# A change to a kernel

A Trainium2 kernel in raw Bass. Each change is traced through the code before it is run; then its result is given, and at the end why.

## The inputs

From the reference program:

~~~python
D_MODEL = 1024
BATCH = 1
SEQ = 256
DEPTH = 2
MEM_LEN = 256
EPS = 1e-6
RW_HEAD = 64
RW_HEADS = D_MODEL // RW_HEAD
RW_DECAY_LORA = 64
RW_AAA_LORA = 64
RW_MV_LORA = 32
RW_GN_EPS = 64e-5
GDN_HEAD = 128
GDN_HEADS = D_MODEL // GDN_HEAD
GDN_CONV = 4
GDN_CHUNK = 64
MLA_HEADS = 8
MLA_HEAD = D_MODEL // MLA_HEADS
MLA_Q_RANK = 256
MLA_KV_RANK = 256
IDX_HEADS = 8
IDX_HEAD = 64
TOPK_MAX = 256
Q_BLOCK = 128
XA_HEADS = 4
XA_HEAD = D_MODEL // XA_HEADS
D_FF = 2816
N_EXPERTS = 8
TOP_K = 2
D_FF_EXPERT = 3584
N_DENSE = (DEPTH + 1) // 2
N_MOE = DEPTH // 2
A_SPLITS = (D_MODEL, D_MODEL, D_MODEL, RW_DECAY_LORA, RW_AAA_LORA)
B_SPLITS = (3 * D_MODEL, GDN_HEADS, GDN_HEADS)
C_SPLITS = (MLA_Q_RANK, MLA_KV_RANK, IDX_HEAD, IDX_HEADS)
A_IN = sum(A_SPLITS)
B_IN = sum(B_SPLITS)
C_IN = sum(C_SPLITS)
G_IN = 3 * D_MODEL
D_IN = A_IN + B_IN + C_IN + G_IN
kernel_name = 'hybrid_rwkv7_gdn_dsa_moe_block'
~~~

The reference program's inputs, by name, type and shape:

~~~text
x: float32 [1, 256, 1024]
mem: float32 [1, 256, 1024]
norm_mix: float32 [2, 1024]
w_in: float32 [2, 1024, 9944]
rw_mu: float32 [2, 3200]
rw_w0: float32 [2, 1024]
rw_w2: float32 [2, 64, 1024]
rw_a0: float32 [2, 1024]
rw_a2: float32 [2, 64, 1024]
rw_k_k: float32 [2, 1024]
rw_k_a: float32 [2, 1024]
rw_r_k: float32 [2, 16, 64]
rw_gn_g: float32 [2, 1024]
rw_gn_b: float32 [2, 1024]
rw_v0: float32 [1, 1024]
rw_v1: float32 [1, 1024, 32]
rw_v2: float32 [1, 32, 1024]
gdn_conv: float32 [2, 4, 3072]
gdn_A_log: float32 [2, 8]
gdn_dt_bias: float32 [2, 8]
gdn_norm_g: float32 [2, 128]
mla_q_norm: float32 [2, 256]
mla_w_uq: float32 [2, 256, 1024]
mla_kv_norm: float32 [2, 256]
mla_w_uk: float32 [2, 256, 8, 128]
mla_w_uv: float32 [2, 256, 8, 128]
idx_w_q: float32 [2, 256, 512]
idx_k_g: float32 [2, 64]
idx_k_b: float32 [2, 64]
w_mix_out: float32 [2, 1024, 1024]
mem_norm: float32 [1024]
norm_xattn: float32 [2, 1024]
xa_w_q: float32 [2, 1024, 1024]
xa_w_kv: float32 [2, 1024, 2048]
xa_w_o: float32 [2, 1024, 1024]
norm_ffn: float32 [2, 1024]
ffn_w_gate: float32 [1, 1024, 2816]
ffn_w_up: float32 [1, 1024, 2816]
ffn_w_down: float32 [1, 2816, 1024]
moe_router: float32 [1, 1024, 8]
moe_w_gate: float32 [1, 8, 1024, 3584]
moe_w_up: float32 [1, 8, 1024, 3584]
moe_w_down: float32 [1, 8, 3584, 1024]
final_norm: float32 [1024]
~~~

## The kernel

This version passes the check below. Parts that the changes do not touch are left out, as marked.

~~~python
import math
from contextlib import ExitStack
import numpy as np
import concourse.bass as bass
from concourse import mybir
F32 = mybir.dt.float32
ALU = mybir.AluOpType
ACT = mybir.ActivationFunctionType
AX = mybir.AxisListType
P = 128
D = 1024
T = 256
LAYERS = 2
KT = D // P
TT = T // P
EPS = 1e-6
RW_N = 64
RW_CHUNKS = T // RW_N
# ... lines 19 to 24 left out
NE = 8
A_IN, B_IN = 3 * D + 128, 3 * D + 16
C0 = A_IN + B_IN
G0 = C0 + 256 + 256 + 64 + 8
DECAY = math.exp(-0.5)
SLOT = 2048
# ... lines 31 to 37 stand in the diff
FILL, TAKEN = -3.0e38, -3.39e38
PARAMS = [("norm_mix", 8), ("mu", 25), ("w0", 8), ("a0", 8), ("k_k", 8), ("k_a", 8), ("r_k", 8),
          ("gn_g", 8), ("gn_b", 8), ("v0", 8), ("norm_xattn", 8), ("norm_ffn", 8), ("q_norm", 2),
          ("kv_norm", 2), ("gdn_norm", 1), ("kI_g", 1), ("kI_b", 1), ("mem_norm", 8), ("conv", 96),
          ("A_log", 1), ("dt_bias", 1)]
# ... lines 43 to 47 left out
CONSTS = [("ident", 128), ("ones", 128), ("blk", 128), ("maskbd", 128), ("antibd", 128),
          ("maskGA", 128), ("maskGB", 128), ("gdnmask", 256), ("level", 64 * LEVELS), ("eye2", 64),
          ("fill", 512), ("cumask", 512), ("slot", T)]
CCOL, NCONST = {}, 0
# ... lines 52 to 54 left out
def make_consts():
# ... lines 56 to 60 left out
    c = {
        "ident": s == t, "ones": np.ones((P, P)), "blk": same, "maskbd": same, "antibd": ~same,
# ... lines 63 to 70 left out
    q = i[:, None]
    k = np.arange(T)[None, :]
    c["fill"] = np.concatenate([np.where(k <= q + P * a, 0.0, FILL) for a in range(TT)], 1)
    return np.concatenate([np.asarray(c[n], np.float32).reshape(P, w) for n, w in CONSTS], 1)
SEMS = ("in_dma par_dma mem_dma wl_dma slot0 slot1 slot2 slot3 slot4 slot5 weights_used "
# ... lines 76 to 82 stand in the diff
        "ml_sq ml_ss ml_ms ml_sd ml_n kI_m kI_v kI_var kI_ms kI_sd kI_n ix_full ix_rl ix_free "
        "at_L at_max at_exp at_p at_T at_PT at_O at_Of mix_full "
        "w_hi w_lo wb_used f_hi act_f gu_full silu act_t down_full rt_full rt_d rt_e "
        "mo_xT mo_tok mo_m mo_A mo_yb mo_g0 mo_xg mo_used mo_act mo_tr mo_ah mo_al "
        "mo_gat mo_GA mo_gtr mo_GT mo_y mo_sc mo_x").split()
# ... lines 88 to 92 left out
    def inc(self, name):
        self.sent[name] = self.sent.get(name, 0) + 1
        self.latest = name
        return self.sems[name], 1
    def last(self):
        return self.sems[self.latest], self._at(self.latest, self.sent[self.latest])
    def need(self, name, k=1, spare=0, view=None):
        n = self.seen[name, view] = self.seen.get((name, view), 0) + k
        return self._at(name, n - spare) if n > spare else None
# ... lines 102 to 112 left out
def build(nc, x, mem, consts, params, w_in, w2, a2, v1, v2, w_uq, w_uk, w_uv, w_qI, w_mix, xa_q, xa_kv, xa_o,
          ff_g, ff_u, ff_d, router, me_g, me_u, me_d, final_norm, v_first, out):
    ctx = ExitStack()
    with ctx:
        def sb(name, shape):
            return ctx.enter_context(nc.sbuf_tensor(name, shape, F32))
        S = {n: ctx.enter_context(nc.semaphore(n)) for n in SEMS}
# ... lines 120 to 134 left out
        arena = sb("arena", [P, MIXF])
# ... lines 136 to 142 left out
        def area(*shape):
            nonlocal at
            v = view(arena, at, *shape)
            at += math.prod(shape)
            assert at <= MIXF
            return v
# ... lines 149 to 154 left out
        branch = rkv[:, 0:KT, :]
# ... lines 156 to 158 left out
        lora, vlo = area(T), area(T)
        vf_at = at
        ZR, BKt, Vad, GA, GB, XT = (area(4, 4, P) for _ in range(6))
        vfirst = view(arena, vf_at, KT, T)
        Ym1 = area(4, P)
# ... lines 164 to 171 stand in the diff
        at = BASE
        gt = area(10, T)
        g8, b8, ab = rkv[:, 16], rkv[:, 17], rkv[:, 18:22]
        gbt = view(arena, 22 * T, TT, 16)
        ab_at = at
# ... lines 177 to 188 left out
        HALF = (slice(0, 64), slice(64, P))
# ... lines 190 to 192 left out
        def rw_set(i, n):
            return (GA[0:64, n, :, 0:64], GB[64:P, n, :, 64:P]), XT[:, n], *RW_INV[i]
# ... lines 195 to 199 left out
        qf = branch
# ... lines 201 to 221 left out
        w_parts = [parts(FFN_SLOT) for _ in range(FFN_BUFS)]
# ... lines 223 to 238 left out
        def C(name, a=0, b=None):
            lo, w = CCOL[name]
            return cs[:, lo + a:lo + (w if b is None else b)]
        def pc(l, name, j=0):
            return par[:, l, PCOL[name] + j:PCOL[name] + j + 1]
        def b4(ap, n=4):
            return ap.unsqueeze(1).to_broadcast([ap.shape[0], n, ap.shape[1]])
        def bk(i, lo=0, w=512):
            return bank[i][:, lo:lo + w]
        def bk4(i):
            return bank[i][:, :].rearrange("p (a b) -> p a b", a=4)
        def slot_ap(s):
            return ring[:, s * SLOT:(s + 1) * SLOT]
        def beside(main, side, per=1, turns=None):
            n = 0
            for _ in main or ():
                for _ in range(per):
# ... lines 256 to 258 left out
            if side is not None and turns is None:
                for _ in side:
# ... lines 261 to 370 left out
        def _(sp):
# ... lines 372 to 440 left out
        def _(pe):
# ... lines 442 to 445 left out
            def tr(o, i_):
                return tr_(o, i_, C("ident")[0:i_.shape[0], 0:i_.shape[0]])
# ... lines 448 to 452 left out
            def chunk(slots):
                s, _ = pe_s.next(slots)
# ... lines 455 to 505 left out
            def invert(sets, corners=None):
                quarter = lambda ap, q: ap[:, 64 * q:64 * q + 64]
                if corners is not None:
                    for i, nt in enumerate(corners):
                        for k in range(4):
                            m = tr(bk(4 + i, k * P, P), nt[:, k, :])
                        m.then_inc(S["inv_V"], 1)
                for i, (nt, xt_, vu, w) in enumerate(sets):
# ... lines 514 to 516 left out
                    m.then_inc(S["inv_F"], 1)
                for i, (nt, xt_, vu, w) in enumerate(sets):
                    if corners is not None:
                        pe.wait_ge(S["inv_VU"], c.need("inv_VU"))
                    mm(bk4(4 + i)[:, :, 64:P], C("ident"), b4(C("eye2")), start=True, stop=True, skip_group_check=True)
                    for h, p_ in enumerate(HALF):
                        m = mm(bk4(4 + i)[p_, :, 0:64], C("eye2")[p_], nt[h], start=False, stop=True, skip_group_check=True)
                    m.then_inc(S["inv_V"], 1)
                for b in range(LEVELS):
                    last = b == LEVELS - 1
                    for i, (nt, xt_, vu, w) in enumerate(sets):
                        pe.wait_ge(S["inv_W"], c.need("inv_W"))
                        pe.wait_ge(S["inv_VU"], c.need("inv_VU"))
                        if not last:
                            for q in range(4):
                                for h, p_ in enumerate(HALF):
                                    m = mm(quarter(bk(2 + i), q)[p_], vu[p_, q, 0:64], w[p_, b % 2, 64 * q:64 * q + 64], start=False, stop=True, skip_group_check=True)
                            m.then_inc(S["inv_F"], 1)
                        f = slice(64 * last, P)
                        for q in range(4):
                            for h, p_ in enumerate(HALF):
                                m = mm(bk4(4 + i)[p_, q, f], w[p_, b % 2, 64 * q:64 * q + 64], vu[p_, q, f], start=False, stop=True, skip_group_check=True)
                        m.then_inc(S["inv_V"], 1)
                        yield i
                pe.wait_ge(S["inv_XT"], c.need("inv_XT", len(sets)))
                if corners is not None:
                    for i, (nt, xt_, vu, w) in enumerate(sets):
                        for k in range(4):
                            m = mm(quarter(bk(2 + i), k)[0:64], xt_[0:64, k, 0:64], C("eye2")[0:64], start=not k, stop=True, skip_group_check=True)
                        m.then_inc(S["inv_F"], 1)
                        for k in range(4):
                            m = mm(quarter(bk(4 + i), k)[0:64], gB[64:P, i, 0, k, :], xt_[64:P, k, 64:P], start=not k, stop=True, skip_group_check=True)
                        m.then_inc(S["inv_V"], 1)
                    yield 0
                    for i in range(len(sets)):
                        pe.wait_ge(S["inv_W"], c.need("inv_W"))
                        pe.wait_ge(S["inv_VU"], c.need("inv_VU"))
                        for k in range(4):
                            m = mm(quarter(bk(2 + i), k)[0:64], gB[0:64, i, 0, k, :], gB[0:64, i, 1, k, :], start=not k, stop=True, skip_group_check=True)
                        m.then_inc(S["inv_F"], 1)
                    yield 1
                    pe.wait_ge(S["inv_W"], c.need("inv_W", len(sets)))
            def dense_beside(chunks, slot, step):
                for _ in range(chunks):
# ... lines 561 to 589 left out
            def front_rw(cp):
# ... lines 591 to 597 left out
                mm(bk(6), C("blk"), tw(4), start=True, stop=True)
                pe.wait_ge(S["rw_bon"], c.need("rw_bon"))
                mm(bk(0), C("blk"), tw(5), start=True, stop=True).then_inc(S["rw_sums"], 1)
                yield
                yield
                pe.wait_ge(S["rw_fm"], c.need("rw_fm"))
                for p in range(2):
# ... lines 605 to 611 stand in the diff
                    if p:
                        pe.wait_ge(S["rw_tm"], c.need("rw_tm"))
                    for q in range(4):
                        m = tr(bk(6, q * P, P), BK[:, 4 * p + q, :])
                        if q == 3:
# ... lines 617 to 620 left out
                    for q in range(4):
                        m = tr(bk(6, q * P, P), VV[:, q, :])
# ... lines 623 to 626 left out
            def rwkv(l):
# ... lines 628 to 658 left out
                for g in range(2):
                    a, b = front_rw(2 * g), front_rw(2 * g + 1)
                    if g:
                        for i, _ in enumerate(recur_rw(0)):
# ... lines 663 to 665 left out
                    for n, _ in enumerate(a):
# ... lines 667 to 671 left out
                for i in range(4):
                    mm(bk(GN_BANK[i]), C("blk"), branch[:, 2 * i:2 * i + 2, :], start=True, stop=True).then_inc(S["gn_m"], 1)
                fill(side, 4)
                for i in range(4):
                    pe.wait_ge(S["gn_sq"], c.need("gn_sq"))
                    mm(bk(GN_BANK[i]), C("blk"), tmp[:, 2 * i:2 * i + 2, :], start=True, stop=True).then_inc(S["gn_v"], 1)
                    if i % 2:
                        fill(side, 4)
# ... lines 680 to 731 stand in the diff
                for h in heads:
                    sel = C("ident")[0:8, h:h + 1].to_broadcast([8, P])
                    mm(bk(b_bc, 0, T), sel, g8[0:8, :], start=True, stop=True)
                    mm(bk(b_bc, T, T), sel, b8[0:8, :], start=True, stop=True).then_inc(S["gd_bc"], 1)
                    pe.wait_ge(S["gd_sq"], c.need("gd_sq"))
                    mm(bk(b_ss), C("ones"), gt[:, 0:2, :], start=True, stop=True).then_inc(S["gd_ss"], 1)
# ... lines 738 to 744 left out
                    tr(bk(b_tr, 0, P), gt[:, 3, 0:P])
                    for t in range(TT):
                        m = tr(bk(b_tr, (1 + t) * P, P), qkv[:, 16 + h, t * P:(t + 1) * P])
# ... lines 748 to 752 left out
            def gdn(l):
                pe.wait_ge(S["gd_g"], c.need("gd_g"))
                pe.wait_ge(S["gd_ab"], c.need("gd_ab"))
                for t in range(TT):
                    release(tr(bk(4, 16 * t, 8), g8[0:8, t * P:(t + 1) * P]))
                    m = tr(bk(4, 16 * t + 8, 8), b8[0:8, t * P:(t + 1) * P])
# ... lines 759 to 767 left out
                for i in range(4):
                    pe.wait_ge(S["gt_sq"], c.need("gt_sq"))
                    mm(bk(2), C("ones"), gt[:, 0:2, :], start=True, stop=True).then_inc(S["gt_ss"], 1)
                    for _ in range(4):
# ... lines 772 to 805 left out
            def attention(heads, kt, kf, vt, side=None):
# ... lines 807 to 815 left out
                for h in range(heads):
                    if h + 1 < heads:
# ... lines 818 to 869 left out
            def mla(l):
# ... lines 871 to 887 left out
                mm(bk(3, 0, T), C("blk"), kI, start=True, stop=True).then_inc(S["kI_m"], 1)
                proj_chunks(1, memf)
                pe.wait_ge(S["kI_v"], c.need("kI_v"))
                mm(bk(3, T, T), C("blk"), mt[:, 4, :], start=True, stop=True).then_inc(S["kI_var"], 1)
# ... lines 892 to 982 left out
            def gather(e, r, o):
                part, k0 = r // 4, 2 * (r % 4)
# ... lines 985 to 1140 left out
        def _(pool):
# ... lines 1142 to 1147 left out
        def _(act):
            c = Counter(S)
            sc = nc.scalar
            def norm(src, gain, l, dst, x_new=(0, 0)):
# ... lines 1152 to 1162 left out
                for k in range(KT // 2):
# ... lines 1164 to 1166 left out
                    sc.activation(dst[:, k, :], bk(4 + k // 2, (k % 2) * 256, T), ACT.Copy, scale=pc(l, gain, k)).then_inc(*c.inc("feat_ready"))
                c.skip("norm_T", 2)
            nproj = [0]
            def side_evac(dst, src):
                act.wait_ge(S["proj_full"], c.need("proj_full"))
                act.wait_ge(*c.last())
                sc.activation(dst, src, ACT.Copy).then_inc(*c.inc("proj_evac"))
# ... lines 1174 to 1180 left out
            def inverted(sets, corners=False):
                if corners:
                    for i in range(len(sets)):
                        act.wait_ge(S["inv_V"], c.need("inv_V"))
                        act.wait_ge(*c.last())
                        sc.activation(gB[64:P, i, 0], bk4(4 + i)[64:P, :, 0:64], ACT.Copy).then_inc(*c.inc("inv_VU"))
                for b in range(LEVELS):
                    for i, (nt, xt_, vu, w) in enumerate(sets):
                        act.wait_ge(S["inv_V"], c.need("inv_V"))
                        act.wait_ge(*c.last())
                        sc.activation(vu, bk4(4 + i), ACT.Copy).then_inc(*c.inc("inv_VU"))
                        yield i
                for i, (nt, xt_, vu, w) in enumerate(sets):
                    act.wait_ge(S["inv_V"], c.need("inv_V"))
                    for h, p_ in enumerate(HALF):
                        act.wait_ge(*c.last())
                        sc.activation(xt_[p_, :, p_], bk4(4 + i)[p_, :, 64:P], ACT.Copy).then_inc(*c.inc("inv_XT" if h else "act_step"))
                if corners:
                    yield 0
                    for i in range(len(sets)):
                        act.wait_ge(S["inv_V"], c.need("inv_V"))
                        act.wait_ge(*c.last())
                        sc.activation(gB[0:64, i, 1], bk(4 + i, 0, T)[0:64].rearrange("p (a b) -> p a b", a=4), ACT.Copy).then_inc(*c.inc("inv_VU"))
# ... lines 1204 to 1209 left out
            def side_gates(dst, units):
                for j in range(KT):
                    for _ in range(units - 1):
# ... lines 1213 to 1215 left out
            def gdn_beside():
                for n in range(24):
                    for _ in range(3):
# ... lines 1219 to 1221 left out
                for _ in range(7):
# ... lines 1223 to 1230 left out
            def front_rw(l, cp):
                def values(p):
                    j = 2 * cp + p
                    act.wait_ge(*c.last())
                    sc.activation(VV[0:64, :, 64:128], rkv[0:64, 16 + j, :].rearrange("p (a b) -> p a b", a=4), ACT.Copy).then_inc(*c.inc("act_step"))
                    act.wait_ge(*c.last())
                    sc.activation(VV[64:128, :, 0:64], rkv[64:128, 16 + j, :].rearrange("p (a b) -> p a b", a=4), ACT.Copy).then_inc(*c.inc("rw_vv"))
                values(0)
                act.wait_ge(S["rw_lora"], c.need("rw_lora"))
                for p in range(2):
                    act.wait_ge(*c.last())
                    sc.activation(tmp[:, 0 + p, :], bk(0, p * T, T), ACT.Sigmoid, bias=pc(l, "w0", 2 * cp + p)).then_inc(*c.inc("act_step"))
                    act.wait_ge(*c.last())
                    sc.activation(tmp[:, 6 + p, :], bk(1, p * T, T), ACT.Sigmoid, bias=pc(l, "a0", 2 * cp + p)).then_inc(*c.inc("rw_sig" if p else "act_step"))
# ... lines 1245 to 1248 left out
                sc.activation(tw(4), tw(4), ACT.Ln).then_inc(*c.inc("act_step"))
# ... lines 1250 to 1253 left out
                sc.activation(tw(2), tw(1), ACT.Exp, scale=-DECAY).then_inc(*c.inc("act_step"))
                act.wait_ge(*c.last())
                sc.activation(tw(0), tw(0), ACT.Exp, scale=-DECAY).then_inc(*c.inc("act_step"))
# ... lines 1257 to 1262 left out
                for p in range(2):
# ... lines 1264 to 1266 left out
                    sc.activation(BKt[:, s], bk4(6), ACT.Copy).then_inc(*c.inc("rw_tm"))
                    yield
                    act.wait_ge(S["rw_tr"], c.need("rw_tr"))
                    act.wait_ge(*c.last())
                    sc.activation(Vad[:, s], bk4(6), ACT.Copy).then_inc(*c.inc("rw_tm"))
# ... lines 1272 to 1288 stand in the diff
                    if due is not None:
                        act.wait_ge(S["raw_free"], due)
                    evac(raw[:, n % 4, 3:259])
                act.wait_ge(S["raw_free"], c.need("raw_free", 0))
                side = gdn_beside()
# ... lines 1294 to 1297 left out
                if l:
                    act.wait_ge(S["vlow_full"], c.need("vlow_full"))
                    act.wait_ge(*c.last())
                    sc.activation(vlo[0:32, :], bk(2, 0, T)[0:32], ACT.Copy).then_inc(*c.inc("vlow"))
# ... lines 1302 to 1314 left out
                for g in range(2):
                    a, b = front_rw(l, 2 * g), front_rw(l, 2 * g + 1)
                    if g:
                        for i, _ in enumerate(recur_rw(0)):
# ... lines 1319 to 1321 left out
                    for n, _ in enumerate(a):
# ... lines 1323 to 1326 left out
                for i, _ in enumerate(recur_rw(1)):
# ... lines 1328 to 1334 left out
                for i in range(4):
# ... lines 1336 to 1338 left out
                    sc.activation(o, o, ACT.Ln).then_inc(*c.inc("act_step"))
# ... lines 1340 to 1347 left out
            def silu(l, n):
                act.wait_ge(S["raw_free"], 49 * l + 25 + 4 * n + 4)
                act.wait_ge(*c.last())
                sc.activation(qkv[:, 4 * n:4 * n + 4, 0:T], qkv[:, 4 * n:4 * n + 4, 0:T], ACT.Silu).then_inc(*c.inc("rkv_ready" if n == 5 else "act_step"))
            def decays(l):
# ... lines 1353 to 1356 left out
                sc.activation(ab[0:8, 0, :], a_raw, ACT.Abs, bias=pc(l, "dt_bias")[0:8]).then_inc(*c.inc("act_step"))
                act.wait_ge(*c.last())
                sc.activation(ab[0:8, 3, :], a_raw, ACT.Relu, bias=pc(l, "dt_bias")[0:8]).then_inc(*c.inc("act_step"))
                act.wait_ge(*c.last())
                sc.activation(small[0:8, 8:9], pc(l, "A_log")[0:8], ACT.Exp).then_inc(*c.inc("act_step"))
                act.wait_ge(*c.last())
                sc.activation(ab[0:8, 1, :], ab[0:8, 0, :], ACT.Exp, scale=-1.0).then_inc(*c.inc("act_step"))
# ... lines 1364 to 1367 left out
            def front_gd(heads, bufs):
                gt, kq, dec, (b_bc, b_ss, b_kk, b_tr) = bufs
                for h in heads:
# ... lines 1371 to 1375 left out
                    sc.activation(gt[:, 4:6, :], gt[:, 4:6, :], ACT.Ln).then_inc(*c.inc("act_step"))
# ... lines 1377 to 1380 left out
                    sc.activation(small[:, 32 + h:33 + h], small[:, 24 + h:25 + h], ACT.Exp).then_inc(*c.inc("act_step"))
# ... lines 1382 to 1387 left out
                    sc.activation(ktm[:, h, :], bk(b_tr, 0, P), ACT.Copy, scale=small[:, 32 + h:33 + h]).then_inc(*c.inc("act_step"))
                    act.wait_ge(*c.last())
                    sc.activation(vtm[:, h].rearrange("p a b -> p (a b)"), bk(b_tr, P, T), ACT.Copy).then_inc(*c.inc("gd_tm"))
                    yield
            def recur_gd(g):
                for t in range(TT):
# ... lines 1394 to 1398 left out
                    sc.activation(branch[:, 4 * g:4 * g + 4, t * P:(t + 1) * P], bk4(6), ACT.Copy).then_inc(*c.inc("gr_Of"))
                    yield
            def gdn(l):
# ... lines 1402 to 1408 left out
                for i in range(4):
                    act.wait_ge(S["gt_ms"], c.need("gt_ms"))
                    act.wait_ge(*c.last())
                    sc.activation(gt[:, 4:6, :], gt[:, 2:4, :], ACT.Ln).then_inc(*c.inc("act_step"))
# ... lines 1413 to 1417 left out
            def attention(heads, kt, masked, side=None):
                for h in range(heads):
# ... lines 1420 to 1428 left out
                    sc.activation(PT[:, h % 2, :], bk(4 + h % 2), ACT.Copy).then_inc(*c.inc("at_PT"))
                    for d in range(kt):
# ... lines 1431 to 1433 left out
                        sc.activation(branch[:, j, :], bk(6 + j % 2, 0, T), ACT.Copy).then_inc(*c.inc("at_Of"))
                    if side is not None:
                        next(side)
            def cross():
# ... lines 1438 to 1445 left out
                for h in range(4):
                    act.wait_ge(S["at_T"], c.need("at_T"))
                    act.wait_ge(*c.last())
                    sc.activation(PT[:, h % 2, :], bk(4 + h % 2), ACT.Copy).then_inc(*c.inc("at_PT"))
                    if h < 2:
                        weights(h + 2)
                    for j in (2 * h, 2 * h + 1):
                        act.wait_ge(S["at_O"], c.need("at_O"))
                        act.wait_ge(*c.last())
                        sc.activation(branch[:, j, :], bk(6 + j % 2, 0, T), ACT.Copy).then_inc(*c.inc("at_Of"))
# ... lines 1456 to 1515 left out
            def moe():
# ... lines 1517 to 1540 left out
                def outputs(e):
                    act.wait_ge(S["mo_used"], used(STEPS * (e + 1), 5 if e < NE - 1 else 1))
                    if e:
                        act.wait_ge(S["mo_yb"], 4 * e)
                    for b in range(4):
                        sc.activation(yT[:, 2 * b:2 * b + 2, :], bk(3 + b).rearrange("p (a b) -> p a b", a=2), ACT.Copy).then_inc(S["mo_y"], 1)
# ... lines 1547 to 1576 left out
                for n in range(NE * STEPS):
                    e, f = n // STEPS, n % STEPS
                    more = n < NE * STEPS - 1
# ... lines 1580 to 1633 left out
        def _(dve):
# ... lines 1635 to 1664 left out
            def convs(l):
                for n in range(24):
# ... lines 1667 to 1670 left out
                    for i in range(1, 4):
                        if i == 2:
                            yield
                        v.scalar_tensor_tensor(dst, qkv[:, n + 1, i:i + T], pc(l, "conv", 24 * i + n), dst,
                                                 ALU.mult, ALU.add).then_inc(*c.inc("raw_free" if i == 3 else "dve_step"))
                        dve.wait_ge(*c.last())
                    yield
            def gated(g, first, last):
                c.skip("proj_evac", KT)
                for i in range(2):
                    t = slice(4 * i, 4 * i + 4)
                    dve.wait_ge(S["gate_sig"], c.need("gate_sig"))
                    v.tensor_tensor(yacc[:, t, :] if first else branch[:, t, :], g[:, t, :], branch[:, t, :], ALU.mult).then_inc(*c.inc("dve_step"))
                    dve.wait_ge(*c.last())
                    if not first:
                        v.tensor_tensor(yacc[:, t, :], yacc[:, t, :], branch[:, t, :], ALU.add).then_inc(*c.inc("merged" if last and i else "dve_step"))
                        dve.wait_ge(*c.last())
            def inverted(sets, corners=False):
                q4 = lambda ap: ap.rearrange("p (a b) -> p a b", a=4)
                for b in range(LEVELS):
                    for i, (nt, xt_, vu, w) in enumerate(sets):
                        dve.wait_ge(S["inv_F"], c.need("inv_F"))
                        v.tensor_tensor(q4(w[:, b % 2, :]), q4(bk(2 + i, 0, T)), b4(C("level", 64 * b, 64 * b + 64)), ALU.mult).then_inc(*c.inc("inv_W"))
                        dve.wait_ge(*c.last())
                        yield i
                if corners:
                    yield 0
                    for i in range(len(sets)):
                        dve.wait_ge(S["inv_F"], c.need("inv_F"))
                        v.tensor_copy(gB[0:64, i, 0], q4(bk(2 + i, 0, T)[0:64])).then_inc(*c.inc("inv_W"))
                        dve.wait_ge(*c.last())
                    yield 1
                    for i, (nt, xt_, vu, w) in enumerate(sets):
                        dve.wait_ge(S["inv_F"], c.need("inv_F"))
                        v.tensor_copy(xt_[0:64, :, 64:P], q4(bk(2 + i, 0, T)[0:64])).then_inc(*c.inc("inv_W"))
# ... lines 1706 to 1708 left out
            def front_rw(l, cp):
# ... lines 1710 to 1719 left out
                for p in range(2):
                    v.tensor_scalar(bon[:, p, :], icl[:, p, :], -1.0, pc(l, "k_a", j + p), ALU.add, ALU.mult).then_inc(*c.inc("dve_step"))
                    dve.wait_ge(*c.last())
                v.scalar_tensor_tensor(kx, bon, 1.0, k_, ALU.add, ALU.mult).then_inc(*c.inc("dve_step"))
# ... lines 1724 to 1728 left out
                v.tensor_tensor_scan(cum.rearrange("p a b -> p (a b)"), C("cumask"), sig.rearrange("p a b -> p (a b)"), 0.0, ALU.mult, ALU.add).then_inc(*c.inc("dve_step"))
# ... lines 1730 to 1733 left out
                v.tensor_scalar(nrm, bank[6][:, :].rearrange("p (a b) -> p a b", a=2), EPS, None, ALU.add).then_inc(*c.inc("rw_nrm"))
                dve.wait_ge(*c.last())
                v.tensor_tensor(k_, bank[0][:, :].rearrange("p (a b) -> p a b", a=2), v_, ALU.mult).then_inc(*c.inc("dve_step"))
# ... lines 1737 to 1739 left out
                v.tensor_tensor(kk, kk, nrm, ALU.mult).then_inc(*c.inc("dve_step"))
                dve.wait_ge(*c.last())
                v.tensor_tensor(icl, kk, icl, ALU.mult).then_inc(*c.inc("dve_step"))
                dve.wait_ge(*c.last())
                dve.wait_ge(S["rw_exp"], c.need("rw_exp"))
                for lo in (0, 64):
                    p_ = slice(lo, lo + 64)
# ... lines 1747 to 1749 left out
                    v.tensor_tensor(BK[p_, :, za], f(icl), f(cum), ALU.mult).then_inc(*c.inc("dve_step"))
                    dve.wait_ge(*c.last())
                    v.tensor_tensor(BK[p_, :, zb], f(kx), f(cum), ALU.mult).then_inc(*c.inc("dve_step"))
                    dve.wait_ge(*c.last())
                    v.scalar_tensor_tensor(zr[:, :, za], f(kk), -1.0, f(sig), ALU.mult, ALU.mult).then_inc(*c.inc("dve_step"))
                    dve.wait_ge(*c.last())
                    v.tensor_tensor(zr[:, :, zb], f(r_), f(dec_), ALU.mult).then_inc(*c.inc("rw_fm" if lo else "dve_step"))
                    dve.wait_ge(*c.last())
                for p in range(2):
                    v.tensor_copy(wc[:, s + p, :], dec_[:, p, 63:T:64]).then_inc(*c.inc("dve_step"))
                    dve.wait_ge(*c.last())
                yield
                for p in range(2):
                    dve.wait_ge(S["rw_G"], c.need("rw_G"))
                    v.tensor_tensor(GA[:, s + p], bk4(0), b4(C("maskGA")), ALU.mult).then_inc(*c.inc("dve_step"))
                    dve.wait_ge(*c.last())
                    v.tensor_tensor(GB[:, s + p], bk4(1), b4(C("maskGB")), ALU.mult).then_inc(*c.inc("rw_N"))
                    dve.wait_ge(*c.last())
                    yield
            def rwkv(l):
                pad_raw()
                for n in range(25):
                    dst = rkv[:, n, :] if n < 24 else lora
                    dve.wait_ge(S["proj_evac"], c.need("proj_evac"))
                    v.tensor_tensor(dst, raw[:, n % 4, 2:258], raw[:, n % 4, 3:259], ALU.subtract).then_inc(*c.inc("dve_step"))
                    dve.wait_ge(*c.last())
                    v.scalar_tensor_tensor(dst, dst, pc(l, "mu", n), raw[:, n % 4, 3:259], ALU.mult, ALU.add).then_inc(*c.inc("raw_free"))
                    dve.wait_ge(*c.last())
                for p_, o_ in (HALF, HALF[::-1]):
                    v.memset(XT[p_, :, :, o_], 0.0).then_inc(*c.inc("dve_step"))
                    dve.wait_ge(*c.last())
                if l:
                    dve.wait_ge(S["mem_dma"], 48)
                    for j in range(KT):
                        d = tmp[:, 2 + j % 2, :]
                        v.tensor_tensor(d, vfirst[:, j, :], rkv[:, 16 + j, :], ALU.subtract).then_inc(*c.inc("dve_step"))
                        dve.wait_ge(*c.last())
                        dve.wait_ge(S["vres_sig"], c.need("vres_sig"))
                        v.tensor_tensor(d, d, tmp[:, j % 2, :], ALU.mult).then_inc(*c.inc("dve_step"))
                        dve.wait_ge(*c.last())
                        v.tensor_tensor(rkv[:, 16 + j, :], rkv[:, 16 + j, :], d, ALU.add).then_inc(*c.inc("vres_done"))
                        dve.wait_ge(*c.last())
                for lo in (0, 64):
                    v.memset(VV[lo:lo + 64, :, lo:lo + 64], 0.0).then_inc(*c.inc("dve_step"))
                    dve.wait_ge(*c.last())
                conv = convs(l)
                for g in range(2):
                    a, b = front_rw(l, 2 * g), front_rw(l, 2 * g + 1)
                    if g:
                        for i, _ in enumerate(recur_rw(0)):
# ... lines 1800 to 1802 left out
                    for _ in a:
# ... lines 1804 to 1810 left out
                for i in range(4):
                    o, m = branch[:, 2 * i:2 * i + 2, :], tmp[:, 2 * i:2 * i + 2, :]
                    dve.wait_ge(S["gn_m"], c.need("gn_m"))
                    v.scalar_tensor_tensor(o, b2(GN_BANK[i]), -1.0 / 64, o, ALU.mult, ALU.add).then_inc(*c.inc("dve_step"))
# ... lines 1815 to 1817 left out
                for i in range(4):
                    dve.wait_ge(S["gn_v"], c.need("gn_v"))
                    v.tensor_scalar(tmp[:, 2 * i:2 * i + 2, :], b2(GN_BANK[i]), 1.0 / 64, GN_EPS, ALU.mult, ALU.add).then_inc(*c.inc("gn_var"))
                    dve.wait_ge(*c.last())
                for i in range(4):
                    o = branch[:, 2 * i:2 * i + 2, :]
                    dve.wait_ge(S["gn_sd"], c.need("gn_sd"))
                    v.tensor_tensor(o, o, tmp[:, 2 * i:2 * i + 2, :], ALU.mult).then_inc(*c.inc("dve_step"))
                    dve.wait_ge(*c.last())
                    for j in (2 * i, 2 * i + 1):
                        v.tensor_scalar(branch[:, j, :], branch[:, j, :], pc(l, "gn_g", j), pc(l, "gn_b", j), ALU.mult, ALU.add).then_inc(*c.inc("dve_step"))
                        dve.wait_ge(*c.last())
                    v.tensor_tensor(o, o, rkv[:, 8 + 2 * i:10 + 2 * i, :], ALU.add).then_inc(*c.inc("gn_y" if i == 3 else "dve_step"))
                    dve.wait_ge(*c.last())
                dve.wait_ge(S["gd_abs"], c.need("gd_abs"))
                v.tensor_tensor(ab[0:8, 2, :], ab[0:8, 2, :], ab[0:8, 3, :], ALU.add).then_inc(*c.inc("dve_step"))
                dve.wait_ge(*c.last())
                v.tensor_scalar(ab[0:8, 2, :], ab[0:8, 2, :], small[0:8, 8:9], -1.0, ALU.mult, ALU.mult).then_inc(*c.inc("dve_step"))
                dve.wait_ge(*c.last())
                for t in range(TT):
                    s = slice(t * P, t * P + P)
                    v.tensor_tensor_scan(g8[0:8, s], C("ones")[0:8, :], ab[0:8, 2, s], 0.0, ALU.mult, ALU.add).then_inc(*c.inc("gd_g" if t else "dve_step"))
# ... lines 1840 to 1874 stand in the diff
                for h in heads:
                    q_, k_ = qkv[:, h, 0:T], qkv[:, 8 + h, 0:T]
                    v.tensor_tensor(gt[:, 0, :], q_, q_, ALU.mult).then_inc(*c.inc("dve_step"))
                    dve.wait_ge(*c.last())
# ... lines 1879 to 1881 left out
                    v.tensor_scalar(gt[:, 4:6, :], t2(bk(b_ss)), EPS, None, ALU.add).then_inc(*c.inc("gd_nrm"))
# ... lines 1883 to 1885 left out
                        v.tensor_scalar(dec[:, t, :], bk(b_bc, t * P, P), gbt[:, t, h:h + 1], 0.0, ALU.subtract, ALU.min).then_inc(*c.inc("dve_step"))
                        dve.wait_ge(*c.last())
                    v.tensor_scalar(small[:, 24 + h:25 + h], gbt[:, 0, h:h + 1], -1.0, bk(b_bc, P - 1, 1), ALU.mult, ALU.add).then_inc(*c.inc("gd_dif"))
# ... lines 1889 to 1891 left out
                    v.tensor_tensor(gt[:, 3, :], k_, gt[:, 7, :], ALU.mult).then_inc(*c.inc("dve_step"))
                    dve.wait_ge(*c.last())
                    v.scalar_tensor_tensor(kq[:, :, 1, :], t2(q_), P ** -0.5, t2(gt[:, 6, :]), ALU.mult, ALU.mult).then_inc(*c.inc("dve_step"))
                    dve.wait_ge(*c.last())
                    v.tensor_tensor(kq[:, :, 0, :], t2(gt[:, 3, :]), t2(bk(b_bc, T, T)), ALU.mult).then_inc(*c.inc("dve_step"))
                    dve.wait_ge(*c.last())
                    v.tensor_tensor(ke[:, h, :], gt[:, 3, :], gt[:, 2, :], ALU.mult).then_inc(*c.inc("dve_step"))
# ... lines 1899 to 1905 left out
                    v.tensor_tensor(m, bk(b_kk).rearrange("p (a b c) -> p a b c", a=2, b=2),
                                      dec.unsqueeze(2).to_broadcast([P, TT, 2, P]), ALU.mult).then_inc(*c.inc("dve_step"))
                    dve.wait_ge(*c.last())
                    v.tensor_tensor(gNT[:, h], m[:, :, 0, :], b4(C("gdnmask", 0, P), 2), ALU.mult).then_inc(*c.inc("dve_step"))
                    dve.wait_ge(*c.last())
                    v.tensor_tensor(gAT[:, h], m[:, :, 1, :], b4(C("gdnmask", P, 2 * P), 2), ALU.mult).then_inc(*c.inc("gd_N"))
                    dve.wait_ge(*c.last())
                    yield
            def gdn(l):
                dve.wait_ge(S["rkv_ready"], c.need("rkv_ready", 2))
                dve.wait_ge(S["gd_gT"], c.need("gd_gT"))
                v.tensor_copy(gbt, bk(4, 0, 32).rearrange("p (a b) -> p a b", a=2)).then_inc(*c.inc("dve_step"))
# ... lines 1918 to 1927 left out
                for i in range(4):
                    o = branch[:, 2 * i:2 * i + 2, :]
# ... lines 1930 to 1932 left out
                    v.tensor_scalar(gt[:, 2:4, :], t2(bk(2)), 1.0 / P, EPS, ALU.mult, ALU.add).then_inc(*c.inc("gt_ms"))
# ... lines 1934 to 1938 left out
            def recur_gd(g):
                for t in range(TT):
# ... lines 1941 to 1943 left out
                    else:
                        dve.wait_ge(S["gr_in"], c.need("gr_in"))
                        v.tensor_tensor(gR, src, bk4(0), ALU.subtract).then_inc(*c.inc("dve_step"))
# ... lines 1947 to 1954 left out
                    v.tensor_copy(gV, bk4(1)).then_inc(*c.inc("gr_Vs"))
                    dve.wait_ge(*c.last())
                    yield
                    if t == 0:
                        dve.wait_ge(S["gr_S"], c.need("gr_S"))
                        v.tensor_copy(gS, bk4(0)).then_inc(*c.inc("gr_Ss"))
                        dve.wait_ge(*c.last())
                    yield
            def attention(heads, masked):
                neg = negm.rearrange("p a b -> p (a b)")
                for h in range(heads):
                    dve.wait_ge(S["at_L"], c.need("at_L"))
                    if masked:
                        v.tensor_tensor(Lm[:, h % 2, :], bk(2 + h % 2), neg, ALU.add).then_inc(*c.inc("dve_step"))
# ... lines 1969 to 2001 left out
            def mla(l):
# ... lines 2003 to 2006 left out
                v.scalar_tensor_tensor(kI, bk(3, 0, T), -1.0 / 64, kI, ALU.mult, ALU.add).then_inc(*c.inc("dve_step"))
# ... lines 2008 to 2011 left out
                v.tensor_scalar(mt[:, 4, :], bk(3, T, T), 1.0 / 64, EPS, ALU.mult, ALU.add).then_inc(*c.inc("kI_ms"))
                dve.wait_ge(*c.last())
                v.tensor_scalar(mt[:, 0:2, :], bk(2).rearrange("p (a b) -> p a b", a=2), 1.0 / 256, EPS,
                                  ALU.mult, ALU.add).then_inc(*c.inc("ml_ms"))
# ... lines 2016 to 2021 left out
                v.tensor_scalar(kI, kI, pc(l, "kI_b"), None, ALU.add).then_inc(*c.inc("kI_n"))
# ... lines 2023 to 2032 left out
                for n in range(16):
# ... lines 2034 to 2039 left out
                    else:
                        v.scalar_tensor_tensor(score[:, qt, :], rl[:, n % 4, :], w_, score[:, qt, :], ALU.mult, ALU.add).then_inc(*c.inc("ix_free"))
                        dve.wait_ge(*c.last())
                v.tensor_tensor(score, score, C("fill").rearrange("p (a b) -> p a b", a=2), ALU.add).then_inc(*c.inc("dve_step"))
# ... lines 2044 to 2050 left out
                v.tensor_scalar(negm, score, (FILL + TAKEN) / 2, -1.0, ALU.is_le, ALU.add).then_inc(*c.inc("dve_step"))
                dve.wait_ge(*c.last())
                v.scalar_tensor_tensor(negm, negm, 1e30, C("fill").rearrange("p (a b) -> p a b", a=2), ALU.mult, ALU.add).then_inc(*c.inc("dve_step"))
# ... lines 2054 to 2102 left out
                v.tensor_copy(lg, bk(3, 0, 16).rearrange("p (a b) -> p a b", a=2)).then_inc(*c.inc("dve_step"))
                dve.wait_ge(*c.last())
                def first_max(src, m, s):
                    v.tensor_reduce(m, src, AX.X, ALU.max).then_inc(*c.inc("dve_step"))
                    dve.wait_ge(*c.last())
                    v.tensor_tensor(s, src, m.unsqueeze(2).to_broadcast([P, TT, NE]), ALU.is_equal).then_inc(*c.inc("dve_step"))
# ... lines 2109 to 2112 left out
                    v.scalar_tensor_tensor(s, cum, 1.0, s, ALU.is_equal, ALU.mult).then_inc(*c.inc("dve_step"))
# ... lines 2114 to 2116 left out
                v.scalar_tensor_tensor(l2, s1, -1e30, lg, ALU.mult, ALU.add).then_inc(*c.inc("dve_step"))
# ... lines 2118 to 2127 left out
                v.tensor_scalar(p2, e2, 1.0, None, ALU.add).then_inc(*c.inc("dve_step"))
# ... lines 2129 to 2131 left out
                v.tensor_tensor(p2, e2, p1, ALU.mult).then_inc(*c.inc("dve_step"))
                dve.wait_ge(*c.last())
                v.tensor_tensor(s1, s1, p1.unsqueeze(2).to_broadcast([P, TT, NE]), ALU.mult).then_inc(*c.inc("dve_step"))
                dve.wait_ge(*c.last())
                v.tensor_tensor(s2, s2, p2.unsqueeze(2).to_broadcast([P, TT, NE]), ALU.mult).then_inc(*c.inc("dve_step"))
                dve.wait_ge(*c.last())
                v.tensor_tensor(gates[:, :, :], s1, s2, ALU.add).then_inc(*c.inc("dve_step"))
# ... lines 2139 to 2154 left out
            def moe():
                def lo():
# ... lines 2157 to 2192 left out
                for n in range(NE * STEPS):
                    e, f = n // STEPS, n % STEPS
                    more = n < NE * STEPS - 1
# ... lines 2196 to 2287 left out
~~~

## The check

Each version is built for the chip and then run in the instruction-level simulator with its race detector on. The run must end, and the outputs must be finite and agree with the reference within bounds. A version can fail by a data race, a semaphore race, a deadlock, NaN or inf, wrong values, a read of memory that it has not written, or a refusal by the build. The simulator fills memory that was never written with NaN and refuses most reads of bytes that still belong to an earlier tile.

## Change 1, to the kernel above

~~~diff
--- before.py
+++ after.py
@@ -31,7 +31,7 @@
 MIX_SLOTS = 4
 TAPS = 260
 FFN_SLOT, FFN_BUFS = 2048, 6
-LEAST = 128
+LEAST = 96
 FE_STEP = 512
 STEPS = FE // FE_STEP
 PASSES = ((0, 0), (0, 1), (1, 0))
@@ -76,7 +76,7 @@
         "dve_step act_step norm_ss norm_ms norm_sd norm_xn norm_T feat_ready feat_half x_new "
         "proj_full proj_evac raw_free gate_sig rkv_ready vlow_full vlow vres_full vres_sig vres_done "
         "rw_lora rw_sig rw_cum rw_exp rw_kksq rw_bon rw_sums rw_nrm rw_sqrt rw_vv rw_fm rw_tr rw_G rw_tm rw_N "
-        "inv_F inv_W inv_V inv_VU inv_XT rc_P1 rc_R rc_U rc_UV rc_P2 rc_S rc_O rc_Sn rc_OT rc_Of "
+        "inv_F inv_W inv_V inv_VU inv_XT rc_P1 rc_R rc_U rc_UV rc_P2 rc_S rc_Sn rc_Of "
         "gn_m gn_sq gn_v gn_var gn_sd gn_y merged "
         "gd_ab gd_abs gd_g gd_gT gd_sq gd_ss gd_nrm gd_sqrt gd_bc gd_eg gd_fm gd_kk gd_dif gd_dec gd_N gd_tr gd_tm "
         "gr_in gr_R gr_V gr_Vs gr_S gr_Ss gr_O gr_Of gt_sq gt_ss gt_ms gt_sd "
@@ -164,8 +164,8 @@
         def tw(i):
             return tmp[:, 2 * i:2 * i + 2, :]
         Wl = area(4, T)
-        Rbd, UV, Oad, Stmp, Wst = (area(4, P) for _ in range(5))
-        Sst = [area(4, P), area(4, P)]
+        Rz, Stmp = area(4, 64), area(4, 64)
+        Sst = [area(4, 64), area(4, 64)]
         wc = area(4, 4)
         X1, BK, VV = view(yflat, 0, 4, P), view(yflat, 512, 8, P), view(yflat, 1536, 4, P)
         RW_INV = [(Ym1, Wl[:, 0:2]), (X1, Wl[:, 2:4])]
@@ -605,7 +605,6 @@
                     s = (2 * cp + p) % 4
                     for q in range(4):
                         mm(bk(0, q * P, P), BK[0:64, 4 * p + q, :], ZR[0:64, s, q, :], start=True, stop=True)
-                    for q in range(4):
                         m = mm(bk(1, q * P, P), BK[64:128, 4 * p + q, :], ZR[64:128, s, q, :], start=True, stop=True)
                         if q == 3:
                             m.then_inc(S["rw_G"], 1)
@@ -680,52 +679,49 @@
                 fill(side, 4)
                 pe.wait_ge(S["gn_y"], c.need("gn_y"))
             def recur_rw(g):
-                def own(b, rhs, q):
-                    for i in range(4):
-                        mm(bk(b, i * P, 64), GA[:, i, q, :], rhs[:, i, 0:64], start=not i, stop=False, skip_group_check=True)
-                        m = mm(bk(b, i * P + 64, 64), GB[:, i, q, :], rhs[:, i, 64:128], start=False, stop=not q and i == 3, skip_group_check=True)
+                heads = [(i, h) for i in range(4) for h in range(2)]
+                def part(b, i, h):
+                    return bk(b, 64 * i, 64)[HALF[h]]
+                def right(q):
+                    for i, h in heads:
+                        z, k = HALF[h], HALF[1 - h]
+                        m = mm(part(2, i, h), (GA, GB)[h][k, i, q, z], Vad[k, i, q, z], start=not i, stop=True, skip_group_check=True)
                     return m
-                def past(b, q):
-                    for i in range(4):
-                        m = mm(bk(b, i * P, P), ZR[:, i, q, :], Sst[q % 2][:, i, :], start=False, stop=i == 3, skip_group_check=True)
-                    return m
-                def transposed():
-                    pe.wait_ge(S["rc_O"], c.need("rc_O"))
-                    for i in range(4):
-                        m = tr(bk(4, i * P, P), Oad[:, i, :])
-                        if i == 3:
-                            m.then_inc(S["rc_OT"], 1)
-                own(2, Vad[:, 0:4, 0, :], 0).then_inc(S["rc_P1"], 1)
+                right(0).then_inc(S["rc_P1"], 1)
                 for q in range(RW_CHUNKS):
                     more = q < RW_CHUNKS - 1
+                    St = Sst[q % 2]
                     pe.wait_ge(S["rc_R"], c.need("rc_R"))
-                    for i in range(4):
-                        m = mm(bk(3, i * P, P), XT[:, i, q, :], Rbd[:, i, :], start=True, stop=True)
-                        if i == 3:
-                            m.then_inc(S["rc_U"], 1)
-                    if q:
-                        transposed()
+                    for i, h in heads:
+                        z = HALF[h]
+                        m = mm(part(3, i, h), XT[z, i, q, z], Rz[z, i, :], start=not i, stop=True, skip_group_check=True)
+                    m.then_inc(S["rc_U"], 1)
                     if more:
-                        own(2, Vad[:, 0:4, q + 1, :], q + 1)
+                        right(q + 1)
                     yield
                     pe.wait_ge(S["rc_UV"], c.need("rc_UV"))
+                    if more:
+                        for i, h in heads:
+                            z = HALF[h]
+                            m = mm(part(4, i, h), BKt[:, i, q, z], Vad[:, i, q, z], start=not i, stop=True, skip_group_check=True)
+                        m.then_inc(S["rc_S"], 1)
                     if q:
                         pe.wait_ge(S["rc_Of"], c.need("rc_Of"))
-                    if more:
-                        for i in range(4):
-                            m = mm(bk(4, i * P, P), BKt[:, i, q, :], UV[:, i, :], start=True, stop=True)
-                            if i == 3:
-                                m.then_inc(S["rc_S"], 1)
-                    out_ = own(5, UV, q)
-                    if q == 0:
-                        out_.then_inc(S["rc_P2"], 1)
+                    for i, h in heads:
+                        z, r = HALF[h], HALF[1 - h]
+                        m = mm(part(5, i, h), Vad[:, i, q, z], (GA, GB)[h][:, i, q, r], start=not i, stop=True, skip_group_check=True)
+                    if q:
+                        for i, h in heads:
+                            z, r = HALF[h], HALF[1 - h]
+                            m = mm(part(5, i, h), St[z, i, :], ZR[z, i, q, r], start=False, stop=True, skip_group_check=True)
+                    m.then_inc(S["rc_P2"], 1)
                     if more:
                         pe.wait_ge(S["rc_Sn"], c.need("rc_Sn"))
-                        past(2, q + 1).then_inc(S["rc_P1"], 1)
-                    if q:
-                        past(5, q).then_inc(S["rc_P2"], 1)
-                    yield
-                transposed()
+                        for i, h in heads:
+                            z = HALF[h]
+                            m = mm(part(2, i, h), ZR[z, i, q + 1, z], Sst[(q + 1) % 2][z, i, :], start=False, stop=True, skip_group_check=True)
+                        m.then_inc(S["rc_P1"], 1)
+                    yield
                 pe.wait_ge(S["rc_Of"], c.need("rc_Of"))
             def front_gd(heads, bufs):
                 gt, kq, dec, (b_bc, b_ss, b_kk, b_tr) = bufs
@@ -1272,17 +1268,12 @@
                     if p == 0:
                         values(1)
             def recur_rw(g):
-                def outputs(q):
-                    act.wait_ge(S["rc_OT"], c.need("rc_OT"))
-                    for lo in (0, 64):
-                        act.wait_ge(*c.last())
-                        sc.activation(branch[lo:lo + 64, 4 * g:4 * g + 4, 64 * q:64 * q + 64], bk4(4)[lo:lo + 64, :, 64 - lo:128 - lo], ACT.Copy).then_inc(*c.inc("rc_Of" if lo else "act_step"))
                 for q in range(RW_CHUNKS):
-                    if q:
-                        outputs(q - 1)
-                    yield
-                    yield
-                outputs(RW_CHUNKS - 1)
+                    yield
+                    act.wait_ge(S["rc_P2"], c.need("rc_P2"))
+                    act.wait_ge(*c.last())
+                    sc.activation(branch[:, 4 * g:4 * g + 4, 64 * q:64 * q + 64], bk(5, 0, T).rearrange("p (a b) -> p a b", a=4), ACT.Copy).then_inc(*c.inc("rc_Of"))
+                    yield
             def rwkv(l):
                 for n in range(25):
                     due = c.need("raw_free", 1, spare=4)
@@ -1840,35 +1831,28 @@
                     dve.wait_ge(*c.last())
                 gated(gate_rw, True, False)
             def recur_rw(g):
-                def scales(q):
-                    for i in range(4):
-                        v.tensor_scalar(Wst[:, i, :], C("maskbd"), wc[:, i, q:q + 1], None, ALU.mult).then_inc(*c.inc("dve_step"))
-                        dve.wait_ge(*c.last())
+                q4 = lambda n: bk(n, 0, T).rearrange("p (a b) -> p a b", a=4)
                 def right_side():
                     dve.wait_ge(S["rc_P1"], c.need("rc_P1"))
-                    v.tensor_tensor(Rbd, bk4(2), b4(C("maskbd")), ALU.mult).then_inc(*c.inc("rc_R"))
+                    v.tensor_copy(Rz, q4(2)).then_inc(*c.inc("rc_R"))
                     dve.wait_ge(*c.last())
                 right_side()
-                scales(0)
                 for q in range(RW_CHUNKS):
                     dve.wait_ge(S["rc_U"], c.need("rc_U"))
-                    v.tensor_tensor(UV, bk4(3), Vad[:, 0:4, q, :], ALU.add).then_inc(*c.inc("rc_UV"))
-                    dve.wait_ge(*c.last())
+                    for h, p_ in enumerate(HALF):
+                        v.tensor_copy(Vad[p_, :, q, p_], q4(3)[p_]).then_inc(*c.inc("rc_UV" if h else "dve_step"))
+                        dve.wait_ge(*c.last())
                     yield
                     if q < RW_CHUNKS - 1:
                         dve.wait_ge(S["rc_S"], c.need("rc_S"))
                         if q:
-                            v.tensor_tensor(Stmp, bk4(4), Sst[q % 2], ALU.add).then_inc(*c.inc("dve_step"))
+                            v.tensor_tensor(Stmp, q4(4), Sst[q % 2], ALU.add).then_inc(*c.inc("dve_step"))
                             dve.wait_ge(*c.last())
-                        v.tensor_tensor(Sst[(q + 1) % 2], Stmp if q else bk4(4), Wst, ALU.mult).then_inc(*c.inc("rc_Sn"))
-                        dve.wait_ge(*c.last())
-                        if q < RW_CHUNKS - 2:
-                            scales(q + 1)
+                        v.tensor_tensor(Sst[(q + 1) % 2], Stmp if q else q4(4), wc[:, :, q:q + 1].to_broadcast([P, 4, 64]), ALU.mult).then_inc(*c.inc("rc_Sn"))
+                        dve.wait_ge(*c.last())
                         right_side()
-                    dve.wait_ge(S["rc_P2"], c.need("rc_P2"))
-                    v.tensor_tensor(Oad, bk4(5), b4(C("antibd")), ALU.mult).then_inc(*c.inc("rc_O"))
-                    dve.wait_ge(*c.last())
-                    yield
+                    yield
+                dve.wait_ge(S["rc_P2"], c.need("rc_P2", RW_CHUNKS))
             def front_gd(heads, bufs):
                 t2 = lambda ap: ap.rearrange("p (a b) -> p a b", a=2)
                 gt, kq, dec, (b_bc, b_ss, b_kk, b_tr) = bufs
~~~

### Trace

1. Hunks in order.
 - `LEAST` goes from 128 to 96; its readers are left out.
 - `SEMS` loses `rc_O` and `rc_OT`.
 - Arena: five `area(4, P)` and two `Sst` of `[4,P]` become `Rz`, `Stmp` and two `Sst` of `[4,64]`; `wc` moves down.
 - PE `front_rw`: the loops for banks 0 and 1 merge.
 - PE `recur_rw`: per-head 64-wide matmuls in banks 2, 3, 4, 5; no transposes.
 - ACT `recur_rw`: bank 5 is copied straight to `branch`.
 - DVE `recur_rw`: `Rz` copy, U written into `Vad`, decay broadcast from `wc`, no `Oad`, one final `rc_P2` wait.

2. Space. The old buffers took 7*512 = 3584 floats, the new ones 4*256 = 1024. The area run shrinks by 2560 floats, so `assert at <= MIXF` is not endangered here. What `LEAST` gates is left out, and whether 96 suits it stays open.

3. Merged G loop. Each trip writes `bk(0, q*P, P)` from rows 0:64 and `bk(1, q*P, P)` from rows 64:128. Do two row tiles meet in one bank? No, banks 0 and 1 differ. `rw_G` still rides the last matmul (q=3, bank 1), and matmuls complete in program order by the Trainium skill's TensorE page, so both banks are full at the increment. No wait stood between the old loops, so none is bypassed.

4. Layout of `Vad`. `VV[0:64, :, 64:128]` holds values of head 0 and `VV[64:128, :, 0:64]` those of head 1; transposed, V of head h lies at rows `HALF[1-h]`, columns `HALF[h]`. `right(q)` reads `Vad[k, i, q, z]` with k = `HALF[1-h]`: correct. The diagonal block `Vad[z, i, q, z]` is zero, since `VV`'s diagonal blocks are memset. U goes exactly there. `rw_set` takes N from `GA[0:64, ..., 0:64]` and `GB[64:P, ..., 64:P]`, so the b rows and z columns of head h are `HALF[h]`; k rows and r columns are `HALF[1-h]`. `right` gives `G[k,z].T @ V`, time by channel, at partitions z.

5. Algebra. U is `XT[z,z].T @ Rz[z]`, the diagonal of the former full product. State: `BKt[:, z].T @ Vad[:, z]` contracts 128 rows holding b with U and k with V, giving key by value. Output: `Vad[:, z].T @ G[:, r]` gives channel by time, plus `St[z].T @ ZR[z, r]`, also channel by time. ACT copies `bk(5, 0, T)` as [128,4,64] into `branch[:, 4g:4g+4, 64q:64q+64]`, channel on partition: right without a transpose. Decay: `wc[:, :, q:q+1]` is per key channel and broadcasts over 64 values, as `Wst` did inside `maskbd`. Old U plus V was an add on disjoint blocks; two copies into the diagonal equal it.

6. Written bits. `start=not i` is true for (0,0) and (0,1). Does the second clear the first? The PSUM page of the Trainium skill makes the zero region bank times written quadrants; h=0 writes quadrants 0,1 and h=1 quadrants 2,3. Pairs i=1..3 then find clear bits and overwrite. State terms in banks 2 and 5 use `start=False` on columns just written in the same quadrants, so they add. At q=0 bank 5 has no past term and `Sst[0]` is not read; the first `Sst` write is `Sst[1]`, before any read.

7. Row tiles in one bank. In `right`, row tile 64 feeds quadrants 0,1 and row tile 0 feeds 2,3: never one bank and quadrant. The later past term in bank 2 uses row tile 0 on quadrants 0,1. Can it overlap `right(q+1)`? PE first waits `rc_Sn`, which follows `rc_S` from a later matmul, and completion is in order. In bank 5 a K=128 product precedes K=64 ones in the same quadrants. The measured collision concerns different row tiles of one tiling mode; the K=128 product spans all rows. `invert` issues the same pair, `C("ident")` then `C("eye2")[p_]`, in one bank. The skill does not say more on mixed modes, so a small doubt remains.

8. Semaphore counts per group. `rc_P1`: 1 + 3, DVE waits 1 + 3. `rc_R`, `rc_U`, `rc_UV`: 4 and 4. `rc_S`, `rc_Sn`: 3 and 3. `rc_P2`: 4 sent, ACT takes 4 singly, DVE takes 4 at once. `rc_Of`: 4 sent, PE waits at q=1,2,3 and after the loop. PE, ACT and DVE each have their own `Counter`. Balanced.

9. Trips for deadlock. q=0: `rc_R`=1, U, `right(1)`; DVE copies U; PE issues S and out, `rc_P2`=1; DVE forms `Sst[1]`; PE past, `rc_P1`=2. q=2: PE waits `rc_Of`=2, which ACT gives from `rc_P2`=2. q=3: no S; out with `Sst[1]`, `rc_P2`=4, ACT copies. All three generators still yield eight times. ACT's copy of q falls between steps 2q and 2q+1, as does PE's out; no cycle.

10. Reuse. Bank 2: `right(q+1)` follows `rc_R`(q). Bank 3: U(q+1) follows `rc_UV`(q). Bank 4: S(q+1) follows `rc_Sn`(q), whose multiply comes after the bank's reader. Bank 5: out(q) follows `rc_Of`(q-1). `Rz`: rewritten only after `rc_U`(q). `Sst[1]` rewritten at q=2: its PE readers, the past term at q=0 and out at q=1, precede S(2) on PE. `Vad` U blocks are disjoint in bytes from the `Vad[k, ..]` that `right` reads; S and out read them after `rc_UV`.

11. Removed DVE waits. Previously `rc_P2` was awaited before steps 1, 3, 5, 7; now only after the last yield. Side work at step 7 therefore runs before out(3) is known done. `front_rw` for group 1 writes `ZR`, which out(3) reads. Is that write inside step 7? The lines placing side steps (1800 to 1802) and any earlier yields are left out. If the write falls in the later `for _ in a`, the final `dve.wait_ge(S["rc_P2"], c.need("rc_P2", RW_CHUNKS))` closes it. GA and GB writes come after the first visible yield of the front; their placement also rests on left-out lines. For `BKt` and `Vad`, ACT has waited `rc_P2`=4 before its last yield.

12. Operand legality. DVE copies read one PSUM input and keep the partition half; the multiply has at most one PSUM input; matmul starts are 0 or 64. Bank 5 read by ACT [128,256] is fully written by eight products.

13. Weighing. Algebra, zero regions, counts and bank reuse hold in the printed lines. The open points are the mixed modes in bank 5, side work at DVE step 7 and `LEAST`. The riskiest new access is PE's read of `ZR` and `Sst` in out(3) against DVE's next group, closed by the final `rc_P2` wait for work after the loop. The forecast is a pass, with a data race as the main alternative.

Verdict before the run: it passes the check (chance of passing: 77 in 100).

### Result

The version passed the check. It also gave the right result on a Trainium2 chip.

## Why change 1 passed

A near version failed with a data race:

~~~text
RaceCondition: Single-core race (core 0)
WRITE(arena) without proper synchronization with prior op READ(arena) which is PE instruction #979, but this WRITE is only synchronized with PE instructions through #968.
Prior Instruction I-2205 :  PE Matmult out=[dt.float32@bank5_set:[[512, 64], [1, 64]]] in=[dt.float32@arena_set+11200:[[28608, 64], [1, 64]], dt.float32@arena_set+25344:[[28608, 64], [1, 64]]] start_tensor_calc=False stop_tensor_calc=True tile_size=(64, 64) tile_position=(0, 0) 
[cut]
~~~

From that version to this one:

~~~diff
--- before.py
+++ after.py
@@ -1853,4 +1853,5 @@
                         right_side()
                     yield
+                dve.wait_ge(S["rc_P2"], c.need("rc_P2", RW_CHUNKS))
             def front_gd(heads, bufs):
                 t2 = lambda ap: ap.rearrange("p (a b) -> p a b", a=2)
~~~

The easiest break lies in the removed DVE waits. The old DVE loop took `rc_P2` in every trip before masking bank 5 into `Oad`. Now ACT reads bank 5, so the loop's own DVE waits on PE are only `rc_P1`, `rc_U` and `rc_S`. In the last trip there is no `rc_S`; DVE's last news is `rc_U`, while PE still has the output products that read `GA`, `GB`, `Vad`, `Sst` and `ZR`.

The line that holds is `dve.wait_ge(S["rc_P2"], c.need("rc_P2", RW_CHUNKS))`, the only line that differs. Without it the message reports an arena write ordered only through PE #968, against read #979. That read has a 64x64 tile at (0, 0), writes bank 5 and has `start_tensor_calc=False`: the form of `mm(part(5, i, h), St[z, i, :], ZR[z, i, q, r], start=False, ...)` with h=0. If #968 is the last `rc_U` product, two matmuls of side work at the yield, eight products and one more give #979. The writer is not named; it is likely later DVE work that reuses those bytes.

The deciding rule, that a writer must be ordered after another engine's reads, comes from the message and from the Trainium skill's account of independent engines.

The trace in hindsight. The forecast was right, and step 11 decided it: it found the removed waits and named the final `rc_P2` wait that closes work after the loop. The near version's message confirms that hazard.

Step 10 is false in one phrase: for bank 4, "whose multiply comes after the bank's reader". At q=0 the multiply `Stmp if q else q4(4)` is itself the reader; the order through `rc_Sn` still holds.

The counts of steps 2, 8 and 9 recount correctly: 3584, 1024 and 2560 floats; four `rc_P1`, `rc_R`, `rc_U`, `rc_UV`, `rc_P2` and `rc_Of`, three `rc_S` and `rc_Sn`; eight yields.

Steps 2 and 11 rested on left-out lines. The pass settles the doubts over `LEAST`, side work at step 7 and, with the chip's right result, the mixed tile shapes of step 7 for this kernel.

To carry over. When a consumer moves to another engine and the old engine's per-trip wait goes, find what that engine overwrites after the loop, and check that some wait still covers the last trip's reads, where the loop's other handshakes are skipped.
